# A change to a kernel

A Trainium2 kernel in Tile. Each change is traced through the code before it is run; then its result is given, and at the end why.

## The inputs

From the reference program:

~~~python
D_MODEL = 1024
BATCH = 1
SEQ = 1024
DEPTH = 2
N_A = DEPTH // 2
N_B = DEPTH - N_A
N_VRES = max(N_A - 1, 0)
HEAD_DIM = 64
N_HEADS = D_MODEL // HEAD_DIM
D_FF = 4 * D_MODEL
DECAY_LORA = 64
AAA_LORA = 64
MV_LORA = 32
GATE_LORA = 160
Q_BLOCK = 128
N_MOD = 6
NORM_EPS = 1e-6
GN_EPS = 64e-5
L2_EPS = 1e-12
kernel_name = 'yoco_rwkv7_fox_hybrid'
_drawn_inputs = setup_inputs
def setup_inputs(seed: int = 0) -> dict:
    key = jax.random.key(seed)
    keys = iter(jax.random.split(key, 48))
    f32 = jnp.float32
    def nrm(shape, scale):
        return jax.random.normal(next(keys), shape, f32) * scale
    def unif(shape, lo, hi):
        return jax.random.uniform(next(keys), shape, f32, lo, hi)
    D = D_MODEL
    return {
        'x': nrm((BATCH, SEQ, D), 1.0),
        'c': nrm((BATCH, D), 1.0),
        'mod_w': nrm((DEPTH, D, N_MOD * D), 0.2 * D ** -0.5),
        'mod_b': nrm((DEPTH, N_MOD * D), 0.01),
        'norm_mix_g': 1.0 + nrm((DEPTH, D), 0.02),
        'norm_mlp_g': 1.0 + nrm((DEPTH, D), 0.02),
        'mlp_up': nrm((DEPTH, D, D_FF), D ** -0.5),
        'mlp_down': nrm((DEPTH, D_FF, D), D_FF ** -0.5),
        'rw_mu': unif((N_A, 6, D), 0.0, 1.0),
        'rw_wr': nrm((N_A, D, D), D ** -0.5),
        'rw_wk': nrm((N_A, D, D), D ** -0.5),
        'rw_wv': nrm((N_A, D, D), D ** -0.5),
        'rw_wo': nrm((N_A, D, D), D ** -0.5),
        'rw_w0': unif((N_A, D), -6.0, 0.0),
        'rw_w1': nrm((N_A, D, DECAY_LORA), D ** -0.5),
        'rw_w2': nrm((N_A, DECAY_LORA, D), 0.1 * DECAY_LORA ** -0.5),
        'rw_a0': nrm((N_A, D), 0.1),
        'rw_a1': nrm((N_A, D, AAA_LORA), D ** -0.5),
        'rw_a2': nrm((N_A, AAA_LORA, D), 0.1 * AAA_LORA ** -0.5),
        'rw_g1': nrm((N_A, D, GATE_LORA), D ** -0.5),
        'rw_g2': nrm((N_A, GATE_LORA, D), GATE_LORA ** -0.5),
        'rw_kk': 0.85 + nrm((N_A, D), 0.02),
        'rw_ka': 1.0 + nrm((N_A, D), 0.02),
        'rw_rk': nrm((N_A, N_HEADS, HEAD_DIM), 0.1),
        'rw_lnw': 1.0 + nrm((N_A, D), 0.02),
        'rw_lnb': nrm((N_A, D), 0.01),
        'rw_v0': 1.0 + nrm((N_VRES, D), 0.02),
        'rw_v1': nrm((N_VRES, D, MV_LORA), D ** -0.5),
        'rw_v2': nrm((N_VRES, MV_LORA, D), 0.1 * MV_LORA ** -0.5),
        'kv_norm_g': 1.0 + nrm((D,), 0.02),
        'kv_mod_w': nrm((D, 2 * D), 0.2 * D ** -0.5),
        'kv_mod_b': nrm((2 * D,), 0.01),
        'kv_w': nrm((D, 2 * D + N_HEADS), D ** -0.5),
        'kv_fb': unif((N_HEADS,), 1.0, 5.0),
        'kv_kg': 1.0 + nrm((HEAD_DIM,), 0.02),
        'fx_wqg': nrm((N_B, D, 2 * D), D ** -0.5),
        'fx_qg': 1.0 + nrm((N_B, HEAD_DIM), 0.02),
        'fx_wo': nrm((N_B, D, D), D ** -0.5),
        'final_g': 1.0 + nrm((D,), 0.02),
    }
def setup_inputs(seed=0):
    import zlib
    import numpy as np
    out = dict(_drawn_inputs(seed))
    spreads = {}
    factors = {'norm_mix_g': 2.76,
     'rw_w1': 8.0,
     'rw_w2': 8.0,
     'rw_kk': 4.916,
     'rw_ka': 4.842,
     'rw_lnw': 5.403,
     'rw_lnb': 24.213,
     'kv_norm_g': 8.0,
     'kv_mod_b': 8.0,
     'kv_kg': 8.0,
     'fx_qg': 8.0,
     'final_g': 23.912,
     'norm_mlp_g': 3.259}
    for name, (base, spread) in spreads.items():
        noise = np.random.default_rng([zlib.crc32(name.encode()), seed]).standard_normal(out[name].shape)
        drawn = base * np.exp(spread * noise) if base else spread * noise
        out[name] = __import__('jax').numpy.asarray(drawn.astype(out[name].dtype))
    for name, factor in factors.items():
        out[name] = (out[name] * factor).astype(out[name].dtype)
    return out
~~~

## The kernel

This version passes the check below. Parts that the changes do not touch are left out, as marked.

~~~python
from contextlib import ExitStack
import concourse.bass as bass
import concourse.tile as tile
from concourse import mybir
F32 = mybir.dt.float32
F32R = mybir.dt.float32r
BF16 = mybir.dt.bfloat16
AF = mybir.ActivationFunctionType
ALU = mybir.AluOpType
AX = mybir.AxisListType
PSUM = bass.MemoryType.PSUM
T = 1024
HT = 512
D = 1024
KT = 8
NH = 16
HD = 64
# ... lines 18 to 57 left out
class K:
# ... lines 59 to 64 left out
    def col(self, name, i=0, n=1):
        o = PC[name] + i
        return self.prm[:, o:o + n]
# ... lines 68 to 70 left out
    def t(self):
        return self.tp.tile([128, HT], F32, name="t", tag="t")
# ... lines 73 to 76 left out
    def small(self):
        p, tag, n = self.smalls[self.nsmall % len(self.smalls)]
        self.nsmall += 1
        return p.tile([128, HT], F32, name=tag, tag=tag, bufs=n)
# ... lines 81 to 86 left out
        nc.scalar.copy(out=wh, in_=raw)
# ... lines 88 to 97 left out
    def drain(self, g):
        for _ in g:
            pass
    def beside(self, g, other, n):
        due = 0.0
        while True:
            try:
                next(g)
            except StopIteration as e:
                return e.value
            due += n
            self.take(other, int(due))
            due -= int(due)
    def take(self, g, n):
        for _ in range(n):
            next(g, None)
    def proj(self, hs, src, mts, evac, lead=1):
        mts = list(mts)
        for g in [mts[:lead]] + [[m] for m in mts[lead:]]:
            w = [self.load_w(src(m)) for m in g]
            ps = [[self.bank() for _ in hs] for _ in g]
            for js in ([[j] for j in range(len(hs))] if len(g) > 1 else [range(len(hs))]):
                for k in range(KT):
                    for i in range(len(g)):
                        self.mm3([ps[i][j] for j in js], w[i][0][:, k], w[i][1][:, k], [hs[j] for j in js], k, k == 0, k == KT - 1)
                        yield
            for i, m in enumerate(g):
                for p, h in zip(ps[i], hs):
                    evac(m, h[0], p)
    def split(self, out_h, out_l, src, eng=None):
        self.nc.scalar.copy(out=out_h, in_=src)
# ... lines 129 to 143 left out
        ps = self.small()
# ... lines 145 to 147 left out
    def layer_mod(self, l, j, pool=False):
        o = l * 48 + j * 8
        self.mod(self.ap["modw"][l], j * D, PC[f"modb{l}"] + j * 8, self.md[:, o:o + 8], pool)
    def mdc(self, l, j):
        return self.md[:, l * 48 + j * 8:l * 48 + j * 8 + 8]
    def gains(self, g, sc, out):
        self.nc.vector.scalar_tensor_tensor(out=out, in0=sc, scalar=1.0, in1=g, op0=ALU.add, op1=ALU.mult)
# ... lines 155 to 159 left out
    def rms(self, x, out, direct=False):
        self.drain(self.rms_g(x, out, direct))
    def rms_g(self, x, out, direct=False):
        nc = self.nc
        ps = self.small()
        for k in range(KT):
# ... lines 166 to 169 left out
            else:
                nc.gpsimd.tensor_tensor(out=acc, in0=acc, in1=sq, op=ALU.add)
# ... lines 172 to 174 left out
        nc.scalar.activation(out=out, in_=ps, func=AF.Ln, bias=self.eps)
        nc.scalar.activation(out=out, in_=out, func=AF.Exp, scale=-0.5)
        self.newton(ps, self.eps, out, self.t())
    def normed(self, x, rs, A, sh, hh, hl):
        nc = self.nc
        for k in range(KT):
            t = self.t()
            nc.vector.scalar_tensor_tensor(out=t, in0=x[k], scalar=A[:, k:k + 1], in1=rs, op0=ALU.mult, op1=ALU.mult)
            nc.scalar.activation(out=hh[k], in_=t, func=AF.Identity, bias=sh[:, k:k + 1])
            nc.vector.scalar_tensor_tensor(out=hl[k], in0=t, scalar=sh[:, k:k + 1], in1=hh[k].bitcast(F32), op0=ALU.add, op1=ALU.subtract)
    def pool(self, es, name, bufs=1, side="left", space=None):
        kw = dict(space=space) if space else {}
        return es.enter_context(self.tc.tile_pool(name=name, bufs=bufs, side=side, **kw))
    def run(self, stop=99):
        tc, nc, ap = self.tc, self.nc, self.ap
        V, S = nc.vector, nc.scalar
        with ExitStack() as es:
            cp = self.cp = self.pool(es, "const")
# ... lines 193 to 198 left out
            self.gneps = cp.tile([128, 1], F32, name="gneps")
            V.memset(self.gneps, GN_EPS)
            self.ones_d = cp.tile([128, 128], F32, name="ones_d")
            V.memset(self.ones_d, 1.0 / D)
            self.blk_m = cp.tile([128, 128], F32, name="blk_m")
            V.tensor_scalar(out=self.blk_m, in0=self.cst("blk"), scalar1=1.0 / HD, scalar2=None, op0=ALU.mult)
# ... lines 205 to 209 left out
            S.activation(out=self.cact, in_=self.col("c", 0, 8), func=AF.Tanh, scale=0.5)
            V.tensor_scalar(out=self.cact, in0=self.cact, scalar1=0.5, scalar2=0.5, op0=ALU.mult, op1=ALU.add)
            V.tensor_tensor(out=self.cact, in0=self.cact, in1=self.col("c", 0, 8), op=ALU.mult)
            self.a0h = cp.tile([128, 8], F32, name="a0h")
            V.tensor_scalar(out=self.a0h, in0=self.col("a0", 0, 8), scalar1=0.5, scalar2=None, op0=ALU.mult)
            self.kah = cp.tile([128, 8], F32, name="kah")
            V.tensor_scalar(out=self.kah, in0=self.col("ka", 0, 8), scalar1=0.5, scalar2=None, op0=ALU.mult)
            self.ka1 = cp.tile([128, 8], F32, name="ka1")
            V.tensor_scalar(out=self.ka1, in0=self.col("ka", 0, 8), scalar1=-0.5, scalar2=1.0, op0=ALU.mult, op1=ALU.add)
            self.qg8 = cp.tile([128, 1], F32, name="qg8")
            V.tensor_scalar(out=self.qg8, in0=self.col("qg"), scalar1=-HD ** -0.5, scalar2=None, op0=ALU.mult)
            self.md = cp.tile([128, 112], F32, name="md")
            self.A = cp.tile([128, 40], F32, name="A")
            self.G = cp.tile([128, 32], F32, name="G")
            dr = es.enter_context(tc.tile_pool(name="dram", bufs=1, space=bass.MemoryType.DRAM))
            dt = lambda n, s, d=F32: dr.tile(s, d, name=n)
            for n in ("Rd", "kkd", "kpd", "bd", "VTd", "bvd", "yd", "Gd", "od"):
                setattr(self, n, dt(n, [KT, 128, T]))
            self.Vd = dt("Vd", [T, D])
            self.Qd = [dt(n, [KT, 128, T]) for n in ("Qhd", "Qld")]
            self.K2d = [dt(n, [KT, 128, T]) for n in ("Khd", "Kld")]
            self.V2d = dt("V2d", [NH, 128, 8, 128])
            self.rd = dt("rd", [NH, T])
# ... lines 233 to 239 stand in the diff
            pg = self.pool(es, "pg", space=PSUM)
            self.banks, self.nbank = [(pg, "pj", 2)], 0
# ... lines 242 to 269 stand in the diff
            self.smalls = [(pg, "pms", 1), (px, "pmt", 1)]
            x[1] = self.load_x(self.pool(es, "x1"), 1)
            eh = es.enter_context(ExitStack())
# ... lines 273 to 283 stand in the diff
                    self.layer_mod(1, j)
                    self.take(m1, 40)
                for j in range(2):
                    self.mod(ap["kvmodw"], j * D, PC["kvmodb"] + j * 8, self.md[:, 96 + j * 8:104 + j * 8])
                    self.take(m1, 40)
                for o, j in ((16, 2), (24, 5)):
                    V.tensor_scalar(out=self.G[:, o:o + 8], in0=self.mdc(1, j), scalar1=1.0, scalar2=None, op0=ALU.add)
                self.gains(self.col("nmix1", 0, 8), self.mdc(1, 1), self.A[:, 16:24])
                self.gains(self.col("nmlp1", 0, 8), self.mdc(1, 4), self.A[:, 24:32])
                self.gains(self.col("kvg", 0, 8), self.md[:, 104:112], self.A[:, 32:40])
                self.take(m1, 100)
                rs = self.rs = [xq.tile([128, HT], F32, name=f"rs{j}") for j in range(2)]
                self.rms(x[0], rs[0])
                kv = self.norm_half(x, 0, rs[0], self.A[:, 32:40], self.md[:, 96:104], hp)
                self.drain(m1)
            eg.close()
            for n in self.dbg:
                self.tap(n, getattr(self, n))
            if self.tap_x(x, stop, 3):
                ed.close()
                return
            e3 = es.enter_context(ExitStack())
            hp2 = self.pool(e3, "hp2", 8, side="right")
            q0 = []
            self.phase_kv(x, rs, kv, hp1, lambda: q0.append(self.norm_half(x, 0, rs[0], self.A[:, 16:24], self.mdc(1, 0), hp2)))
            eh.close()
            ex.close()
            if stop <= 4:
                return
            self.phase_fox(x, rs, q0[0], hp, pg)
            e3.close()
            self.phase_out(x, hp, pg, es)
    def norm_half(self, x, j, rs, A, sh, hp):
        hh = [hp.tile([128, HT], F32R, name="hh", tag="hh") for k in range(KT)]
# ... lines 318 to 326 stand in the diff
            for j in range(2):
                for k in range(KT):
                    self.nc.sync.dma_start(out=self.ap["out"][k][:, j * HT:(j + 1) * HT], in_=x[j][k])
        return stop == at
    def load_x(self, pool, j):
        x = [pool.tile([128, HT], F32, name=f"x{j}{k}") for k in range(KT)]
# ... lines 333 to 404 stand in the diff
        w1, a1, g1 = lw
        ps = self.bank()
        for k in range(KT):
            xx = self.shift(h[j][k])
            for w, i, o in ((w1, 1, 0), (a1, 4, 64)):
                nc.tensor.matmul(out=ps[o:o + 64], lhsT=w[:, k], rhs=self.mix(h[j][k], xx, i, k), start=k == 0, stop=k == KT - 1)
                yield
        S.activation(out=self.zt[0:64, s], in_=ps[0:64], func=AF.Tanh)
        S.copy(out=al[:, s], in_=ps[64:128])
# ... lines 414 to 427 stand in the diff
        ident = self.cst("ident")
        j = half
        s = slice(j * HT, (j + 1) * HT)
        def e(n, b=2):
            return ev.tile([128, HT], F32, name=n, tag=n, bufs=b)
        def evac_v(m, j, ps):
            v = e("e0")
            S.copy(out=v, in_=ps)
            nc.sync.dma_start(out=self.VTd[m][:, s], in_=v)
            pt = self.small()
            for i in range(4):
                PE.transpose(out=pt[:, i * 128:(i + 1) * 128], in_=v[:, i * 128:(i + 1) * 128], identity=ident)
            ptv = pt.rearrange("p (g c) -> p g c", c=HD)
            mean = ev.tile([128, 8], F32, name="vm", tag="vm")
            V.tensor_reduce(out=mean, in_=ptv, axis=AX.X, op=ALU.add)
            V.tensor_scalar(out=mean, in0=mean, scalar1=1.0 / HD, scalar2=None, op0=ALU.mult)
            vc = e("e1").rearrange("p (g c) -> p g c", c=HD)
# ... lines 445 to 448 left out
        def evac_r(m, j, ps):
            v = e("e0")
            S.copy(out=v, in_=ps)
            nc.sync.dma_start(out=self.Rd[m][:, s], in_=v)
        def evac_k(m, j, ps):
            kkc = self.col("kk", m)
            a2 = ev.tile([64, 128], F32, name="a2", tag="a2")
            nc.sync.dma_start(out=a2, in_=ap["a2"][m])
            kr, kk, at, kp = e("e0"), e("e1"), e("e2", 1), e("e3", 1)
            S.copy(out=kr, in_=ps)
            S.activation(out=kk, in_=kr, func=AF.Square, scale=kkc)
            pn = self.small()
            PE.matmul(out=pn, lhsT=self.cst("blk"), rhs=kk, start=True, stop=True)
            V.tensor_scalar(out=kk, in0=pn, scalar1=1e-24, scalar2=None, op0=ALU.max)
            pa = self.small()
            PE.matmul(out=pa, lhsT=a2, rhs=al[:, s], start=True, stop=True)
            S.activation(out=at, in_=pa, func=AF.Tanh, scale=0.5, bias=self.a0h[:, m:m + 1])
            S.activation(out=kk, in_=kk, func=AF.Ln)
            S.activation(out=kk, in_=kk, func=AF.Exp, scale=-0.5)
            V.scalar_tensor_tensor(out=kk, in0=kr, scalar=kkc, in1=kk, op0=ALU.mult, op1=ALU.mult)
            S.activation(out=kp, in_=at, func=AF.Identity, scale=self.kah[:, m:m + 1], bias=self.ka1[:, m:m + 1])
            V.tensor_tensor(out=kp, in0=kp, in1=kr, op=ALU.mult)
            V.scalar_tensor_tensor(out=at, in0=at, scalar=1.0, in1=kk, op0=ALU.add, op1=ALU.mult)
# ... lines 472 to 475 left out
        for k in range(KT):
            x = self.mix(h[j][k], self.shift(h[j][k]), mu, k)
            a = xj.tile([128, HT], F32R, name="xh", tag="xh")
            b = xj.tile([128, HT], F32R, name="xl", tag="xl")
# ... lines 480 to 482 left out
        yield from self.proj([(j, hh, hl)], lambda m: ap[w][m], range(KT), evac, lead=2)
# ... lines 484 to 487 left out
    def mix(self, h, xx, j, k):
        o = self.t()
        self.nc.vector.scalar_tensor_tensor(out=o, in0=xx, scalar=self.col("mu", j * 8 + k), in1=h[:, 1:HT + 1], op0=ALU.mult, op1=ALU.add)
        return o
    def phase_wkv(self, es):
        tc, nc, ap = self.tc, self.nc, self.ap
        V, S, G, PE = nc.vector, nc.scalar, nc.gpsimd, nc.tensor
        ident = self.cst("ident")
        H = (slice(0, 64), slice(64, 128))
        C = 8
        W = C * HD
        wp = self.pool(es, "wkv", 2)
        pm = self.pool(es, "pm", space=PSUM)
        def lng(n, shape, bufs=2):
            return wp.tile(shape, F32, name=n, tag=n, bufs=bufs)
        def bank(n, bufs=1):
            return pm.tile([128, 512], F32, name=n, tag=n, bufs=bufs)
        P = lng("P", [128, C, HD + 1], 1)
        V.memset(P[:, :, 0:1], 1.0)
        Dm, Dt = lng("Dm", [128, C, HD], 1), lng("Dt", [128, C, HD], 1)
        for d in (Dm, Dt):
            G.memset(d, 0.0)
        eye = lng("eye", [64, 16, 16], 1)
        G.memset(eye, 0.0)
        G.memset(eye.rearrange("p a b -> p (a b)")[:, 0:256:17], 1.0)
# ... lines 513 to 515 left out
        def each(lhs, rhs, rows=64, r0=0, o0=0, n=64, ps=None):
            ps = ps if ps is not None else bank("pl", 2)
            for c in range(C):
                for e in range(2):
                    b, o = e * 64 + r0, e * 64 + o0
                    PE.matmul(out=ps[o:o + rows, c * n:(c + 1) * n], lhsT=lhs(b, c), rhs=rhs(b, c), start=True, stop=True)
                if c == 3 and n == 64:
                    yield
            yield
            return ps[:, 0:C * n].rearrange("p (c t) -> p c t", t=n)
        def early(u, w):
            j, p = divmod(u, KT)
            ts = slice(j * W, (j + 1) * W)
            w2 = lng("w2", [65, 128])
            nc.sync.dma_start(out=w2, in_=ap["w2"][p])
            ar = lng("ar", [128, 2, C, HD], 3)
            bk = lng("bk", [128, 2, C, HD])
            for dst, src in ((ar[:, 0], self.kkd), (bk[:, 0], self.bd), (bk[:, 1], self.kpd), (ar[:, 1], self.Rd)):
                nc.sync.dma_start(out=dst.rearrange("p c t -> p (c t)"), in_=src[p][:, ts])
            sg, Pi = lng("sg", [128, W], 1), lng("Pi", [128, W], 1)
# ... lines 536 to 542 stand in the diff
            ps = bank("pe")
            for i in range(4):
                PE.matmul(out=ps[:, i * 128:(i + 1) * 128], lhsT=sg[:, i * 128:(i + 1) * 128], rhs=self.cst("tri64"), start=True, stop=True)
            yield
            S.activation(out=P[:, :, 1:], in_=c3(ps), func=AF.Exp, scale=-DECAY)
            S.activation(out=Pi, in_=ps, func=AF.Exp, scale=DECAY)
            pc = lng("pc", [128, C], 3)
            G.tensor_copy(out=pc, in_=P[:, :, HD])
            V.scalar_tensor_tensor(out=bk[:, 0], in0=bk[:, 0], scalar=0.5, in1=c3(Pi), op0=ALU.mult, op1=ALU.mult)
            V.scalar_tensor_tensor(out=ar[:, 0], in0=ar[:, 0], scalar=-1.0, in1=P[:, :, 0:64], op0=ALU.mult, op1=ALU.mult)
            lb = lng("lb", [128, C, HD])
            ps = yield from each(lambda b, c: bk[b:b + 64, 0, c], lambda b, c: ar[b:b + 64, 0, c], ps=bank("pe"))
            V.tensor_tensor(out=lb, in0=ps, in1=mask[:, :, 0:64].broadcast_to([128, C, HD]), op=ALU.mult)
            nc.sync.dma_start(out=self.Ld[u], in_=lb)
            kr = lng("kr", [128, W], 1)
            G.tensor_tensor(out=c3(kr), in0=bk[:, 1], in1=ar[:, 1], op=ALU.mult)
            V.tensor_tensor(out=bk[:, 1], in0=bk[:, 1], in1=c3(Pi), op=ALU.mult)
            V.tensor_tensor(out=ar[:, 1], in0=ar[:, 1], in1=P[:, :, 1:], op=ALU.mult)
            lblk = lng("lblk", [64, 16, 16], 1)
# ... lines 562 to 565 left out
            ti = lng("ti", [64, 2, 16, 16], 1)
            tm = lng("tm", [64, 128], 1)
            t16 = ti[:, 0]
            V.tensor_copy(out=t16, in_=eye)
            for s in range(15):
# ... lines 571 to 573 left out
                V.tensor_tensor(out=t16[:, s + 1:, :m], in0=t16[:, s + 1:, :m], in1=t3, op=ALU.add)
            V.tensor_copy(out=ti[:, 1], in_=t16.rearrange("p a b -> p b a"))
            nc.sync.dma_start(out=self.T16d[u].rearrange("i q f -> q i f"), in_=ti.rearrange("p i a b -> p i (a b)"))
            rk = lng("rk", [128, 128], 1)
            V.tensor_scalar(out=rk, in0=self.cst("blk"), scalar1=self.col("rk", p), scalar2=None, op0=ALU.mult)
            bv = lng("bv", [128, W], 1)
            nc.sync.dma_start(out=bv, in_=self.VTd[p][:, ts])
            ps = bank("pe")
            PE.matmul(out=ps, lhsT=rk, rhs=kr, start=True, stop=True)
            yield
            V.tensor_tensor(out=bv, in0=ps, in1=bv, op=ALU.mult)
            nc.sync.dma_start(out=self.bvd[p][:, ts], in_=bv)
            w.update(ar=ar, bk=bk, lb=lb, pc=pc)
        def late(u, w):
            j, p = divmod(u, KT)
            ts = slice(j * W, (j + 1) * W)
# ... lines 590 to 596 left out
            v = lng("v", [128, C, HD])
            for e in range(2):
                nc.sync.dma_start(out=v[H[e]], in_=self.Vd[ts, p * 128 + e * 64:p * 128 + (e + 1) * 64].rearrange("(c s) d -> s c d", s=64))
            lm, mb = lng("lm", [128, C, 2, HD]), lng("mb", [128, C, HD])
# ... lines 601 to 615 left out
            G.tensor_tensor(out=l16, in0=lb, in1=m16, op=ALU.mult)
            x1 = lng("x1", [128, C, HD], 1)
            tt = lng("tt", [128, C, HD])
            ta = lng("ta", [128, C, 32], 1)
            x2 = lng("x2", [128, C, 32], 1)
            ps = yield from each(lambda b, c: l16[b:b + 64, c], lambda b, c: Dm[b:b + 64, c])
            S.copy(out=x1, in_=ps)
            ps = yield from each(lambda b, c: Dt[b:b + 32, c, 0:32], lambda b, c: x1[b:b + 32, c, 0:32], rows=32, n=32)
            ps2 = yield from each(lambda b, c: x1[b:b + 64, c], lambda b, c: Dt[b:b + 64, c])
            for e in range(2):
                r = slice(e * 64, e * 64 + 32)
                V.tensor_tensor(out=ta[r], in0=ps[r], in1=Dm[r, :, 0:32], op=ALU.add)
            V.tensor_tensor(out=tt, in0=ps2, in1=Dt, op=ALU.add)
            ps = yield from each(lambda b, c: lb[b:b + 32, c, 32:64], lambda b, c: ta[b:b + 32, c], rows=32, o0=32, n=32)
            for e in range(2):
                r = slice(e * 64 + 32, e * 64 + 64)
                S.copy(out=x2[r], in_=ps[r])
            ps = yield from each(lambda b, c: x2[b:b + 32, c], lambda b, c: tt[b:b + 32, c, 32:64], rows=32, r0=32, n=32)
            for e in range(2):
                r = slice(e * 64, e * 64 + 32)
                S.copy(out=tt[r, :, 32:64], in_=ps[r])
            w.update(v=v, lm=lm, mb=mb, bt=bt, kt=kt, tt=tt)
        def chain(u, w):
            j, p = divmod(u, KT)
            ar, v, lm, mb, bt, kt, tt, pc = (w[n] for n in ("ar", "v", "lm", "mb", "bt", "kt", "tt", "pc"))
            yp = bank("py")
            st = sp = None
            if j:
                st = self.sv[:, p]
                sp = lng("sp", [128, HD])
                G.tensor_scalar(out=sp, in0=st, scalar1=pc[:, 0:1], scalar2=None, op0=ALU.mult)
            def both(ps, lhs, rhs, start, stop):
                for e in range(2):
                    ins = PE.matmul(out=ps[H[e]], lhsT=lhs[H[e]], rhs=rhs[H[e]], start=start, stop=stop)
                return ins
            for c in range(C):
                first, last = j == 0 and c == 0, j == 1 and c == C - 1
# ... lines 653 to 656 left out
                xs = lng("xs", [128, HD])
                yield ins, S.copy(out=xs, in_=ps)
                ps = bank("pq")[:, 0:HD]
                ins = both(ps, tt[:, c], xs, True, True)
                us = lng("us", [128, HD])
                yield ins, V.tensor_copy(out=us, in_=ps)
                old, ins2 = st, None
                if not last:
                    ps = bank("pq")[:, 0:HD]
                    both(ps, kt[:, c], v[:, c], True, False)
                    both(ps, bt[:, c], us, False, True)
                    st = lng("st", [128, HD], 3) if c + 1 < C else self.sv[:, p]
                    if first:
                        ins2 = V.tensor_scalar(out=st, in0=ps, scalar1=pc[:, c:c + 1], scalar2=None, op0=ALU.mult)
                    else:
                        ins2 = V.scalar_tensor_tensor(out=st, in0=ps, scalar=pc[:, c:c + 1], in1=sp, op0=ALU.mult, op1=ALU.add)
                    if c + 1 < C:
                        sp = lng("sp", [128, HD])
                        G.tensor_scalar(out=sp, in0=st, scalar1=pc[:, c + 1:c + 2], scalar2=None, op0=ALU.mult)
                y = yp[:, c * HD:(c + 1) * HD]
                if not first:
# ... lines 678 to 686 stand in the diff
                g[2] += g[1]
# ... lines 688 to 706 stand in the diff
                        ins = next(ch, None)
                    if ins is None:
                        break
                    with ExitStack() as ea:
                        for i in ins:
                            if i is not None and self.GATE:
# ... lines 713 to 749 stand in the diff
        return j, hh, hl
    def residual(self, x, gain):
        def evac(m, j, ps):
            self.nc.vector.scalar_tensor_tensor(out=x[j][m], in0=ps, scalar=gain[:, m:m + 1], in1=x[j][m], op0=ALU.mult, op1=ALU.add)
        return evac
    def out_fox(self, x, j, hp):
        hh, hl = [], []
        for k in range(KT):
            t = self.t()
            self.nc.sync.dma_start(out=t, in_=self.od[k][:, j * HT:(j + 1) * HT])
            hh.append(hp.tile([128, HT], F32R, name="hh", tag="hh"))
            hl.append(hp.tile([128, HT], F32R, name="hl", tag="hl"))
            self.split(hh[k], hl[k], t)
        yield from self.proj([(j, hh, hl)], lambda m: self.ap["fwo"][m], range(KT), self.residual(x, self.G[:, 16:24]))
    def mlp(self, x, l, js, hp, md):
        nc, ap = self.nc, self.ap
        hs = []
        for j in js:
            rs = md.tile([128, HT], F32, name="mr", tag="mr", bufs=2)
            yield from self.rms_g(x[j], rs)
            hs.append(self.norm_half(x, j, rs, self.A[:, 8 + 16 * l:16 + 16 * l], self.mdc(l, 3), hp))
        gain = self.G[:, 8 + 16 * l:16 + 16 * l]
        mid = {}
        def up(c):
            def evac(m, j, ps):
                h = mid[m, j] = md.tile([128, HT], F32R, name="mh", tag="mh"), md.tile([128, HT], F32R, name="ml", tag="ml")
                r = md.tile([128, HT], F32, name="mr", tag="mr", bufs=2)
                nc.scalar.activation(out=r, in_=ps, func=AF.Relu)
                nc.vector.tensor_tensor(out=r, in0=r, in1=r, op=ALU.mult)
                self.split(*h, r)
            yield from self.proj(hs, lambda m: ap["up"][l][m], range(c * 2, c * 2 + 2), evac, lead=2 if c == 0 else 1)
        def down(c):
            ms = [[(j, [mid[c * 2 + k, j][0] for k in range(2)], [mid[c * 2 + k, j][1] for k in range(2)]) for j in js]][0]
            evac = self.residual(x, gain)
            for q in range(2):
                wh, wl = self.load_w(ap["down"][l][c * 2 + q], (128, 2, 4, 128))
                for i in range(4):
                    ps = [self.bank() for _ in js]
                    for k in range(2):
                        self.mm3(ps, wh[:, k, i], wl[:, k, i], ms, k, k == 0, k == 1)
                        yield
                    for j, p in zip(js, ps):
                        evac(q * 4 + i, j, p)
        yield from up(0)
        for c in range(1, 16):
            yield from up(c)
            yield from down(c - 1)
        yield from down(15)
    def evac_norm(self, ev, dst, gain, n):
        nc = self.nc
        V, S, PE = nc.vector, nc.scalar, nc.tensor
        st = []
        def f(m, j, ps):
            sq = ev.tile([128, HT], F32, name="sq", tag="sq")
            S.activation(out=sq, in_=ps, func=AF.Square)
            pn = self.small()
            PE.matmul(out=pn, lhsT=self.blk_m, rhs=sq, start=True, stop=True)
            st.append((m, j, ps, pn, ev.tile([128, HT], F32, name="rn", tag="rn"), sq))
            if len(st) < n:
                return
            for m, j, ps, pn, rn, sq in st:
                S.activation(out=rn, in_=pn, func=AF.Ln, bias=self.eps)
# ... lines 812 to 822 left out
    def query(self, hs, ev):
        nc = self.nc
        norm = self.evac_norm(ev, self.Qd, self.qg8, 1)
# ... lines 826 to 833 left out
    def phase_kv(self, x, rs, kv, hp1, q0):
        tc, nc, ap = self.tc, self.nc, self.ap
        V, S, PE = nc.vector, nc.scalar, nc.tensor
        ident = self.cst("ident")
        with ExitStack() as es:
            ev = self.pool(es, "evq", 2)
            self.rms(x[1], rs[1])
            def er(n, b=2):
                return ev.tile([128, HT], F32R, name=n, tag=n, bufs=b)
            norm = self.evac_norm(ev, self.K2d, self.col("kg"), 2)
# ... lines 844 to 858 left out
            hs = [kv, self.norm_half(x, 1, rs[1], self.A[:, 32:40], self.md[:, 96:104], hp1)]
# ... lines 860 to 908 left out
            self.drain(g)
    def phase_fox(self, x, rs, q0, hp, pg):
        q1 = self.norm_half(x, 1, rs[1], self.A[:, 16:24], self.mdc(1, 0), hp)
        with ExitStack() as ea:
            wp = self.pool(ea, "att0", 2)
            ev = self.pool(ea, "evq2", 2)
# ... lines 915 to 923 left out
            self.drain(q)
    def phase_out(self, x, hp, pg, es):
        with ExitStack() as em:
            md = self.pool(em, "mid1", 3, side="right")
# ... lines 928 to 930 left out
            m0 = first()
# ... lines 932 to 938 left out
            hp1 = self.pool(es, "hp1", 8)
            md1 = self.pool(es, "mid2", 6)
            self.take(m0, self.NF)
            self.drain(self.out_fox(x, 1, hp1))
            m1 = self.mlp(x, 1, (1,), hp1, md1)
            self.take(m1, 2)
            self.drain(m0)
        self.take(m1, 100)
        self.phase_final(x, 0)
        self.drain(m1)
# ... lines 949 to 953 left out
    def attend(self, half, wp, psa):
        tc, nc = self.tc, self.nc
        V, S, G, PE = nc.vector, nc.scalar, nc.gpsimd, nc.tensor
# ... lines 957 to 988 left out
                o = psa.tile([128, 512], F32, name="ps", tag="ps", bufs=2)
# ... lines 990 to 1075 left out
    def phase_final(self, x, j):
        nc = self.nc
        rs = self.rs[j]
# ... lines 1079 to 1142 left out
~~~

## The check

Each version is built for the chip and then run in the instruction-level simulator with its race detector on. The run must end, and the outputs must be finite and agree with the reference within bounds. A version can fail by a data race, a semaphore race, a deadlock, NaN or inf, wrong values, a read of memory that it has not written, or a refusal by the build. The simulator fills memory that was never written with NaN and refuses most reads of bytes that still belong to an earlier tile. Tile gives a tile its slot at its first write; tiles of one tag take their slots in the order in which the code first writes them, while other ready work may be reordered; a deadlock over slots is found when the kernel is built.

## Change 1, to the kernel above

~~~diff
--- before.py
+++ after.py
@@ -233,7 +233,7 @@
             self.Fd = dt("Fd", [NH, 2, T])
             self.Ld = dt("Ld", [2 * KT, 128, 8, HD])
             self.T16d = dt("T16d", [2 * KT, 2, 64, 256])
-            self.gad = dt("gad", [160, T])
+            self.gad = dt("gad", [128, T])
             self.tp = self.pool(es, "tmp", 4)
             self.wp = self.pool(es, "wring", 3)
             self.weng = nc.gpsimd
@@ -242,28 +242,36 @@
             self.smalls, self.nsmall = [(pg, "pms", 1)], 0
             er = es.enter_context(ExitStack())
             zp = self.pool(er, "zp")
-            self.zt = zp.tile([65, T], F32, name="zt")
+            self.zt = zp.tile([128, T], F32, name="zt")
             self.sv = zp.tile([128, KT, HD], F32, name="sv")
-            self.phase_rwkv(stop)
+            el = es.enter_context(ExitStack())
+            dense = self.phase_rwkv(stop, el)
+            if stop <= 1:
+                return
+            units = self.phase_wkv(er)
+            e1 = es.enter_context(ExitStack())
+            ed = es.enter_context(ExitStack())
+            eg = es.enter_context(ExitStack())
+            x = [None, None]
+            wo = lambda m: ap["wo"][m]
+            def beside():
+                yield from dense
+                el.close()
+                while self.ngated < KT:
+                    yield
+                self.xq = self.pool(e1, "x0", side="right")
+                x[0] = self.load_x(self.xq, 0)
+                self.hp = self.pool(ed, "hp", 8, side="right")
+                self.mid = self.pool(eg, "mid", 3, side="right")
+                hs = self.gated(0, self.hp)
+                yield from self.proj([hs], wo, range(KT), self.residual(x, self.G[:, 0:8]), lead=2)
+                yield from self.mlp(x, 0, (0,), self.hp, self.mid)
+            m0 = beside()
+            units(m0)
+            xq, hp, md = self.xq, self.hp, self.mid
+            er.close()
             if stop <= 2:
                 return
-            e1 = es.enter_context(ExitStack())
-            x = [None, None]
-            xq = self.pool(e1, "x0", side="right")
-            x[0] = self.load_x(xq, 0)
-            ed = es.enter_context(ExitStack())
-            hp = self.pool(ed, "hp", 8, side="right")
-            eg = es.enter_context(ExitStack())
-            gp = self.pool(eg, "gp", 2, side="right")
-            md = self.pool(eg, "mid", 3, side="right")
-            def beside():
-                hs = yield from self.gated(0, hp, gp)
-                yield from self.proj([hs], lambda m: ap["wo"][m], range(KT), self.residual(x, self.G[:, 0:8]), lead=2)
-                yield from self.mlp(x, 0, (0,), hp, md)
-            m0 = beside()
-            self.units(range(8, 16), m0, self.NB)
-            self.wkv.close()
-            er.close()
             ex = es.enter_context(ExitStack())
             px = self.pool(ex, "px", space=PSUM)
             self.banks = [(pg, "pj", 2)] * 2 + [(px, "pk", 4)] * 4
@@ -273,11 +281,12 @@
             hp1 = self.pool(eh, "hp1", 8)
             with ExitStack() as e2:
                 self.mp = self.pool(e2, "mp")
-                gp1 = self.pool(e2, "gp1", 2)
-                hs = self.beside(self.gated(1, hp1, gp1), m0, 2)
-                self.drain(self.proj([hs], lambda m: ap["wo"][m], range(KT), self.residual(x, self.G[:, 0:8]), lead=2))
+                hs = self.gated(1, hp1)
+                self.take(m0, self.ND[0])
+                self.drain(self.proj([hs], wo, range(KT), self.residual(x, self.G[:, 0:8]), lead=2))
                 m1 = self.mlp(x, 0, (1,), hp1, md)
                 self.take(m1, 2)
+                self.take(m0, self.ND[1])
                 self.drain(m0)
                 self.take(m1, 40)
                 for j in range(6):
@@ -318,9 +327,12 @@
         hl = [hp.tile([128, HT], F32R, name="hl", tag="hl") for k in range(KT)]
         self.normed(x[j], rs, A, sh, hh, hl)
         return j, hh, hl
-    NA = 1.5
-    NW = (3, 2)
-    NB = 2.6
+    NA = 1.55
+    NW = (2, 2)
+    NB = 2.5
+    NC = 0.8
+    NG = 0.25
+    ND = (16, 40)
     GATE = True
     def tap_x(self, x, stop, at):
         if stop == at:
@@ -333,72 +345,65 @@
         for k in range(KT):
             self.nc.sync.dma_start(out=x[k], in_=self.ap["xT"][k][:, j * HT:(j + 1) * HT])
         return x
-    def phase_rwkv(self, stop):
+    def phase_rwkv(self, stop, es):
         tc, nc, ap = self.tc, self.nc, self.ap
         V, S, G = nc.vector, nc.scalar, nc.gpsimd
-        with ExitStack() as es:
-            hp1 = self.pool(es, "h1", side="right")
-            ev = self.pool(es, "ev", 2, side="right")
-            xj = self.pool(es, "xj", 8, side="right")
-            al = hp1.tile([64, T], F32, name="al")
-            lw = [hp1.tile([128, KT, n], F32, name=f"lw{n}{i}") for i, n in enumerate((64, 64, 160))]
-            h = [None, [hp1.tile([128, HT + 1], F32, name=f"hb{k}") for k in range(KT)]]
-            with ExitStack() as eh, ExitStack() as ep:
-                hp0 = self.pool(eh, "h0", side="right")
-                self.mp = self.pool(eh, "mp", side="right")
-                pa = self.pool(ep, "pa", space=PSUM)
-                banks = self.banks
-                self.banks = banks * 2 + [(pa, "pk", 4)] * 4
-                h[0] = [hp0.tile([128, HT + 1], F32, name=f"ha{k}") for k in range(KT)]
-                xp = self.pool(ep, "xin")
-                x = [self.load_x(xp, 0), None]
-                for t, n in zip(lw, ("w1", "a1", "g1")):
-                    nc.gpsimd.dma_start(out=t, in_=ap[n])
-                rs = [xp.tile([128, HT], F32, name=f"rs{j}") for j in range(2)]
-                def norm(j):
-                    for k in range(KT):
-                        if j == 0:
-                            G.memset(h[0][k][:, 0:1], 0.0)
-                        else:
-                            G.tensor_copy(out=h[1][k][:, 0:1], in_=h[0][k][:, HT:HT + 1])
-                        t = self.t()
-                        V.scalar_tensor_tensor(out=t, in0=x[j][k], scalar=self.A[:, k:k + 1], in1=rs[j], op0=ALU.mult, op1=ALU.mult)
-                        S.activation(out=h[j][k][:, 1:], in_=t, func=AF.Identity, bias=self.mdc(0, 0)[:, k:k + 1])
-                G.memset(self.zt[64:65], 1.0)
-                self.rms(x[0], rs[0], True)
-                self.layer_mod(0, 1)
-                self.gains(self.col("nmix0", 0, 8), self.mdc(0, 1), self.A[:, 0:8])
-                self.layer_mod(0, 0)
-                norm(0)
-                x[1] = self.load_x(xp, 1)
-                self.drain(self.stream(h, 0, 0, xj, ev, al))
-                self.rms(x[1], rs[1])
-                norm(1)
-                self.layer_mod(0, 2)
-                self.drain(self.lora(h, 0, lw, al))
-                self.layer_mod(0, 3)
-                self.drain(self.stream(h, 0, 1, xj, ev, al))
-                for j in (4, 5):
-                    self.layer_mod(0, j)
-                V.tensor_scalar(out=self.G[:, 0:8], in0=self.mdc(0, 2), scalar1=1.0, scalar2=None, op0=ALU.add)
-                V.tensor_scalar(out=self.G[:, 8:16], in0=self.mdc(0, 5), scalar1=1.0, scalar2=None, op0=ALU.add)
-                self.gains(self.col("nmlp0", 0, 8), self.mdc(0, 4), self.A[:, 8:16])
-                self.banks = banks
-                k0 = self.stream(h, 0, 2, xj, ev, al)
-                self.take(k0, 17)
-            if stop <= 1:
-                return
-            self.wkv = ExitStack()
-            self.units = self.phase_wkv(self.wkv)
-            def beside():
-                yield from k0
-                yield from self.stream(h, 1, 0, xj, ev, al)
-                yield from self.lora(h, 1, lw, al)
-                for i in (1, 2):
-                    yield from self.stream(h, 1, i, xj, ev, al)
-            g = beside()
-            self.units(range(8), g, self.NA)
-            self.drain(g)
+        hp1 = self.pool(es, "h1", side="right")
+        ev = self.pool(es, "ev", 2, side="right")
+        xj = self.pool(es, "xj", 8, side="right")
+        al = hp1.tile([64, T], F32, name="al")
+        lw = [hp1.tile([128, KT, n], F32, name=f"lw{n}{i}") for i, n in enumerate((64, 64, 160))]
+        h = [None, [hp1.tile([128, HT + 1], F32, name=f"hb{k}") for k in range(KT)]]
+        with ExitStack() as eh, ExitStack() as ep:
+            hp0 = self.pool(eh, "h0", side="right")
+            self.mp = self.pool(eh, "mp", side="right")
+            pa = self.pool(ep, "pa", space=PSUM)
+            banks = self.banks
+            self.banks = banks * 2 + [(pa, "pk", 4)] * 4
+            h[0] = [hp0.tile([128, HT + 1], F32, name=f"ha{k}") for k in range(KT)]
+            xp = self.pool(ep, "xin")
+            x = [self.load_x(xp, 0), None]
+            for t, n in zip(lw, ("w1", "a1", "g1")):
+                nc.gpsimd.dma_start(out=t, in_=ap[n])
+            rs = [xp.tile([128, HT], F32, name=f"rs{j}") for j in range(2)]
+            def norm(j):
+                for k in range(KT):
+                    if j == 0:
+                        G.memset(h[0][k][:, 0:1], 0.0)
+                    else:
+                        G.tensor_copy(out=h[1][k][:, 0:1], in_=h[0][k][:, HT:HT + 1])
+                    t = self.t()
+                    V.scalar_tensor_tensor(out=t, in0=x[j][k], scalar=self.A[:, k:k + 1], in1=rs[j], op0=ALU.mult, op1=ALU.mult)
+                    S.activation(out=h[j][k][:, 1:], in_=t, func=AF.Identity, bias=self.mdc(0, 0)[:, k:k + 1])
+            G.memset(self.zt[64:65], 1.0)
+            self.rms(x[0], rs[0], True)
+            self.layer_mod(0, 1)
+            self.gains(self.col("nmix0", 0, 8), self.mdc(0, 1), self.A[:, 0:8])
+            self.layer_mod(0, 0)
+            norm(0)
+            x[1] = self.load_x(xp, 1)
+            self.drain(self.stream(h, 0, 0, xj, ev, al))
+            self.rms(x[1], rs[1])
+            norm(1)
+            self.layer_mod(0, 2)
+            self.drain(self.lora(h, 0, lw, al))
+            self.layer_mod(0, 3)
+            self.drain(self.stream(h, 0, 1, xj, ev, al))
+            for j in (4, 5):
+                self.layer_mod(0, j)
+            V.tensor_scalar(out=self.G[:, 0:8], in0=self.mdc(0, 2), scalar1=1.0, scalar2=None, op0=ALU.add)
+            V.tensor_scalar(out=self.G[:, 8:16], in0=self.mdc(0, 5), scalar1=1.0, scalar2=None, op0=ALU.add)
+            self.gains(self.col("nmlp0", 0, 8), self.mdc(0, 4), self.A[:, 8:16])
+            self.banks = banks
+            k0 = self.stream(h, 0, 2, xj, ev, al)
+            self.take(k0, 17)
+        def beside():
+            yield from k0
+            yield from self.stream(h, 1, 0, xj, ev, al)
+            yield from self.lora(h, 1, lw, al)
+            for i in (1, 2):
+                yield from self.stream(h, 1, i, xj, ev, al)
+        return beside()
     def lora(self, h, j, lw, al):
         nc, S = self.nc, self.nc.scalar
         s = slice(j * HT, (j + 1) * HT)
@@ -414,14 +419,14 @@
         ps = [self.bank() for _ in range(2)]
         for k in range(KT):
             xg = self.mix(h[j][k], self.shift(h[j][k]), 5, k)
-            for p, o, n in ((ps[0], 0, 128), (ps[1], 128, 32)):
-                nc.tensor.matmul(out=p[0:n], lhsT=g1[:, k, o:o + n], rhs=xg, start=k == 0, stop=k == KT - 1)
+            for p, o, n in ((ps[0], 0, 128), (ps[1][96:128], 128, 32)):
+                nc.tensor.matmul(out=p, lhsT=g1[:, k, o:o + n], rhs=xg, start=k == 0, stop=k == KT - 1)
                 yield
-        for p, o, n in ((ps[0], 0, 128), (ps[1], 128, 32)):
-            g = self.t()
-            S.activation(out=g[0:n], in_=p[0:n], func=AF.Tanh, scale=0.5)
-            nc.gpsimd.tensor_scalar(out=g[0:n], in0=g[0:n], scalar1=0.5, scalar2=0.5, op0=ALU.mult, op1=ALU.add)
-            nc.sync.dma_start(out=self.gad[o:o + n, s], in_=g[0:n])
+        g = self.t()
+        for a, p in ((g, ps[0]), (self.zt[96:128, s], ps[1][96:128])):
+            S.activation(out=a, in_=p, func=AF.Tanh, scale=0.5)
+            nc.gpsimd.tensor_scalar(out=a, in0=a, scalar1=0.5, scalar2=0.5, op0=ALU.mult, op1=ALU.add)
+        nc.sync.dma_start(out=self.gad[:, s], in_=g)
     def stream(self, h, half, which, xj, ev, al):
         nc, ap = self.nc, self.ap
         V, S, PE = nc.vector, nc.scalar, nc.tensor
@@ -536,7 +541,7 @@
             ps = bank("pe")
             for i in range(4):
                 t = ts.start + i * 128
-                PE.matmul(out=ps[:, i * 128:(i + 1) * 128], lhsT=self.zt[:, t:t + 128], rhs=w2, start=True, stop=True)
+                PE.matmul(out=ps[:, i * 128:(i + 1) * 128], lhsT=self.zt[0:65, t:t + 128], rhs=w2, start=True, stop=True)
             yield
             S.activation(out=sg, in_=ps, func=AF.Tanh, scale=0.5)
             G.tensor_scalar(out=sg, in0=sg, scalar1=0.5, scalar2=0.5, op0=ALU.mult, op1=ALU.add)
@@ -678,9 +683,36 @@
                     both(y, old, ar[:, 1, c], True, False)
                 both(y, v[:, c], lm[:, c, 1], first, False)
                 yield both(y, us, mb[:, c], False, True), ins2
-            yc = lng("yc", [128, W], 1)
-            S.copy(out=yc, in_=yp)
-            nc.sync.dma_start(out=self.yd[p][:, j * W:(j + 1) * W], in_=yc)
+            w["y"] = y = lng("y", [128, W])
+            S.copy(out=y, in_=yp)
+        gate_a = {}
+        self.ngated = 0
+        def gate(u, w):
+            j, p = divmod(u, KT)
+            s = slice(j * W, (j + 1) * W)
+            y, bv, rs = w["y"], self.t(), self.t()
+            if p == 0:
+                gate_a[j] = lng("ga", [128, W], 1)
+                nc.sync.dma_start(out=gate_a[j], in_=self.gad[:, s])
+            g2 = lng("g2", [128, 2, 128], 1)
+            nc.sync.dma_start(out=g2[:, 0], in_=ap["g2"][p][0:128])
+            nc.sync.dma_start(out=g2[96:128, 1], in_=ap["g2"][p][128:160])
+            nc.sync.dma_start(out=bv, in_=self.bvd[p][:, s])
+            S.activation(out=rs, in_=y, func=AF.Square)
+            ps = self.small()
+            PE.matmul(out=ps, lhsT=self.blk_m, rhs=rs, start=True, stop=True)
+            yield
+            S.activation(out=rs, in_=ps, func=AF.Ln, bias=self.gneps)
+            S.activation(out=rs, in_=rs, func=AF.Exp, scale=-0.5)
+            V.scalar_tensor_tensor(out=y, in0=y, scalar=self.col("lnw", p), in1=rs, op0=ALU.mult, op1=ALU.mult)
+            V.scalar_tensor_tensor(out=y, in0=y, scalar=self.col("lnb", p), in1=bv, op0=ALU.add, op1=ALU.add)
+            ps = self.small()
+            PE.matmul(out=ps, lhsT=g2[:, 0], rhs=gate_a[j], start=True, stop=False)
+            PE.matmul(out=ps, lhsT=g2[96:128, 1], rhs=self.zt[96:128, s], start=False, stop=True)
+            yield
+            V.tensor_tensor(out=y, in0=y, in1=ps, op=ALU.mult)
+            nc.sync.dma_start(out=self.yd[p][:, s], in_=y)
+            self.ngated += 1
         ws = [{} for _ in range(2 * KT)]
         def step(gens):
             for g in gens:
@@ -688,19 +720,19 @@
                 while g[2] >= 1:
                     g[2] -= 1
                     next(g[0], None)
-        def units(us, beside, n):
-            if us[0] == 0:
-                self.drain(early(0, ws[0]))
-                self.drain(late(0, ws[0]))
-                self.drain(early(1, ws[1]))
-            for u in us:
+        def units(beside):
+            self.drain(early(0, ws[0]))
+            self.drain(late(0, ws[0]))
+            self.drain(early(1, ws[1]))
+            last = iter(())
+            for u in range(2 * KT):
                 def prep():
                     if u + 1 < 2 * KT:
                         yield from late(u + 1, ws[u + 1])
                     if u + 2 < 2 * KT:
                         yield from early(u + 2, ws[u + 2])
                 pg = prep()
-                gens = [[pg, 1.1, 0.0], [beside, n, 0.0]]
+                gens = [[pg, 1.1, 0.0], [last, self.NG, 0.0], [beside, self.NA if u < 6 else self.NC if u < 8 else self.NB, 0.0]]
                 ch = chain(u, ws[u])
                 while True:
                     with tc.high_priority():
@@ -713,37 +745,15 @@
                                 ea.enter_context(tc.issue_after(i.ins))
                         step(gens)
                 self.drain(pg)
-                ws[u] = None
+                self.drain(last)
+                last = gate(u, ws[u])
+            self.drain(last)
         return units
-    def gated(self, j, hp, gp):
-        tc, nc, ap = self.tc, self.nc, self.ap
-        V, S, PE = nc.vector, nc.scalar, nc.tensor
-        s = slice(j * HT, (j + 1) * HT)
-        ga = gp.tile([128, HT], F32, name="ga", tag="ga", bufs=1)
-        gb = gp.tile([32, HT], F32, name="gb", tag="gb", bufs=1)
-        nc.sync.dma_start(out=ga, in_=self.gad[0:128, s])
-        nc.sync.dma_start(out=gb, in_=self.gad[128:160, s])
+    def gated(self, j, hp):
         hh, hl = [], []
         for k in range(KT):
-            g2a, g2b = (gp.tile([r, 128], F32, name=n, tag=n) for r, n in ((128, "g2a"), (32, "g2b")))
-            nc.sync.dma_start(out=g2a, in_=ap["g2"][k][0:128])
-            nc.sync.dma_start(out=g2b, in_=ap["g2"][k][128:160])
-            t, bv, rs = self.t(), self.t(), self.t()
-            nc.sync.dma_start(out=t, in_=self.yd[k][:, s])
-            nc.sync.dma_start(out=bv, in_=self.bvd[k][:, s])
-            S.activation(out=rs, in_=t, func=AF.Square)
-            ps = self.small()
-            PE.matmul(out=ps, lhsT=self.blk_m, rhs=rs, start=True, stop=True)
-            yield
-            S.activation(out=rs, in_=ps, func=AF.Ln, bias=self.gneps)
-            S.activation(out=rs, in_=rs, func=AF.Exp, scale=-0.5)
-            V.scalar_tensor_tensor(out=t, in0=t, scalar=self.col("lnw", k), in1=rs, op0=ALU.mult, op1=ALU.mult)
-            V.scalar_tensor_tensor(out=t, in0=t, scalar=self.col("lnb", k), in1=bv, op0=ALU.add, op1=ALU.add)
-            ps = self.small()
-            PE.matmul(out=ps, lhsT=g2a, rhs=ga, start=True, stop=False)
-            PE.matmul(out=ps, lhsT=g2b, rhs=gb, start=False, stop=True)
-            yield
-            V.tensor_tensor(out=t, in0=t, in1=ps, op=ALU.mult)
+            t = self.t()
+            self.nc.sync.dma_start(out=t, in_=self.yd[k][:, j * HT:(j + 1) * HT])
             hh.append(hp.tile([128, HT], F32R, name="hh", tag="hh"))
             hl.append(hp.tile([128, HT], F32R, name="hl", tag="hl"))
             self.split(hh[k], hl[k], t)
~~~

### Trace

1. Diff in order.
 - `gad` shrinks to `[128, T]`; `zt` grows to `[128, T]`.
 - `run` takes a generator `dense` from `phase_rwkv(stop, el)`, opens `x0`, `hp` and `mid` inside `beside`, and calls `units(m0)` once.
 - `gated(1)` becomes a plain call, with `take(m0, …)` after it; the constants NA, NW, NB, NC, NG, ND change.
 - `phase_rwkv` is re-indented onto `el`.
 - `lora` puts the last 32 gate rows on partitions 96:128 of `ps[1]` and `zt`.
 - `early` reads `zt[0:65]`.
 - The chain's `yc` becomes `y` (2 slots); a new `gate` uses `ga`, `g2`, two `t` and tag `pms`.
 - `units` runs u = 0..15 with three generators.
 - `gated` only loads and splits `yd`.

2. `lora` operands. `ps[1][96:128]` takes `g1[:, k, 128:160]`: K=128, M=32, N=512, one bank, output start 96. The Trainium skill's TensorE page allows output starts at 0/32/64/96. `late` already writes a 32-row output at 96 (`o0=32`, e=1). Tanh reads 32 PSUM partitions and writes `zt[96:128, s]`; GpSimd then works in SBUF only. `(g, ps[0])` covers all 128 rows before the store to `gad`. Each row 0:160 keeps one owner.

3. Unwritten bytes of `zt`. Rows 0:64 come from Tanh, row 64 from `G.memset(self.zt[64:65], 1.0)`, rows 96:128 from `lora`; rows 65:95 never. Do readers touch 65:95? `early` reads `zt[0:65, t:t+128]` and `gate` reads `zt[96:128, s]`. Neither does. In `g2`, plane 0 is full and plane 1 has only 96:128 written, which is all that is read.

4. The gate matmul pair. `lhsT=g2[:, 0]`, K=128, start; then `g2[96:128, 1]` with `zt[96:128, s]`, K=32 on row group 96, both operands at the same partitions, M=128, stop. The PSUM page warns about different row tiles writing one bank at once. Here the first matmul occupies all four row groups, group 3 included, so the second cannot run beside it, and matmuls complete in program order. The accumulation covers 160 gate rows, as before.

5. Does the prep read half 1 before `beside` has traced its writes? A chain unit yields three times per chunk, so 24 steps. `early(8)` is traced in unit 6 after `late(7)`, and reads `kkd[0]`, `kpd[0]`, `bd[0]`, `Rd[0]`, `zt` and `VTd[0]` of half 1. `proj` yields 16 for its first pair and 8 for each of six more: 64. If the left-out lines of `stream` add no yield, `k0` has 47 left, stream 0 has 64, `lora` 16+16, stream 1 64, and pair 0 of stream 2 is evacuated when the 16th yield resumes: about 224 resumes. Six units at 1.55 give 144×1.55 = 223. In unit 6 `late(7)` has at least seven visible yields at 1.1, so six or more steps at 0.8 add five: 228. The former 1.5 gave 216 plus 1.5 per step, which is 225 at six steps; the two agree at about ten steps. The margin is small but stays positive. `early(9)` uses the same pair. `early(10)` needs 232 and comes in unit 8, after 223+38 = 261. The last pair, 271, falls in unit 8, well before `early(15)` in unit 13. Left-out yields could shift this.

6. Gate data. `bvd[p]` is written by `early(u)`, traced before chain u; `gad` half 0 by the drained `lora(h, 0)`, half 1 by resume about 143, long before `gate(8)` in unit 9. `gate_a[j]` is filled at p == 0, and its single slot passes to j=1 after gate 7's matmul was traced. `w["y"]` is written after the chain's last yield, before `last = gate(u, ws[u])`.

7. `ngated`. It is set to 0 when `phase_wkv` is called. At 0.25 a gate gets six resumes in 24 steps and needs three; `drain(last)` covers the rest. Gate 7 finishes in unit 8, so `beside` leaves its loop there. All eight `yd` halves are traced before `gated(0)` loads them, and the pools `xq`, `hp`, `mid` exist well before `units` returns. For half 1, `drain(last)` after unit 15 precedes `gated(1)`.

8. Slots. `pms` has one slot, shared by `gate` and `beside`, and `gate` yields between write and read. A stream's `pn` written in between waits for the gate's Ln, which needs only the gate's own matmul. The second gate `ps` comes after the last uses of `rs` and `bv`, so a `beside` tile holding `pms` and wanting a `t` is not blocked by them: `gate` holds at most two of four `t` slots. `lora` holds `xx` and a mix across yields, two more; the next mix waits only for a matmul. The `mlp` norm holds an unprinted number of `t` across its yields, but needs from the `gate` beside it only the `pms` and `t` slots. `y` with two slots: the copy at the end of unit u+2 waits for gate u, drained at u+1. The `issue_after` edges point at chain instructions traced earlier. No cycle appears.

9. Pool order. `el.close()` releases the right side after `dense` ends, then `x0`, `hp`, `mid` open there. On the left `wkv` then `zp` close with `er`, and nothing left-side is open above them by then. PSUM `pm` closes before `px` opens. The `zt` readers are all traced before `er.close()`.

10. Space. During the dense streams the `wkv` pool loses 2 KiB (`yc`) and gains `y` 4, `ga` 2 and `g2` 1: net +5 KiB per partition beside `h1`, `ev`, `xj`. `zt` costs the same per partition. Constants and weight-ring shapes are left out, so the total cannot be formed. Later, `gp`'s removal offsets the growth.

11. Values. Square, `blk_m` mean, Ln/Exp, gains, `bv` and gate product are the old `gated` formulas in the same order, applied per unit; `gated` then splits the product.

12. Forecast. No fault follows from the printed lines. The riskiest new access is `early(8)` reading half 1 under the changed pacing, closed by 223 resumes before unit 6 plus those beside `late(7)`. The remaining risks are the extra 5 KiB and unprinted yields. A pass is the likelier result.

Verdict before the run: it passes the check (chance of passing: 77 in 100).

### Result

The version passed the check.

## Why change 1 passed

A near version produced NaN or inf:

~~~text
NonfiniteError: yd_97 has 65536 nan elements, 100%
~~~

From that version to this one:

~~~diff
--- before.py
+++ after.py
@@ -258,4 +258,6 @@
                 yield from dense
                 el.close()
+                while self.ngated < KT:
+                    yield
                 self.xq = self.pool(e1, "x0", side="right")
                 x[0] = self.load_x(self.xq, 0)
@@ -328,5 +330,6 @@
     NA = 1.55
     NW = (2, 2)
-    NB = 2.3
+    NB = 2.5
+    NC = 0.8
     NG = 0.25
     ND = (16, 40)
@@ -684,4 +687,5 @@
             S.copy(out=y, in_=yp)
         gate_a = {}
+        self.ngated = 0
         def gate(u, w):
             j, p = divmod(u, KT)
@@ -709,4 +713,5 @@
             V.tensor_tensor(out=y, in0=y, in1=ps, op=ALU.mult)
             nc.sync.dma_start(out=self.yd[p][:, s], in_=y)
+            self.ngated += 1
         ws = [{} for _ in range(2 * KT)]
         def step(gens):
@@ -728,5 +733,5 @@
                         yield from early(u + 2, ws[u + 2])
                 pg = prep()
-                gens = [[pg, 1.1, 0.0], [last, self.NG, 0.0], [beside, self.NA if u < 6 else self.NB, 0.0]]
+                gens = [[pg, 1.1, 0.0], [last, self.NG, 0.0], [beside, self.NA if u < 6 else self.NC if u < 8 else self.NB, 0.0]]
                 ch = chain(u, ws[u])
                 while True:
~~~

The easiest place to break is the load of `self.yd` in `gated(0)`. `beside` traces it and `gate` traces the stores. The code decides: dependencies follow the order in which instructions are traced, so a load traced before its store reads unwritten DRAM, which the simulator fills with NaN.

`while self.ngated < KT` holds `beside` until `self.ngated += 1` has followed all eight half-0 stores.

With 24 steps per unit, `dense` needs about 272 resumes if left-out lines add no yields. In the near version six units give 6 × 37 = 222. Unit 6 at 2.3 supplies the other 50 by step 22. By then gate 5 has stored, but `yd[6]` and `yd[7]` have not. The message's 65536 elements are 128 × 512, one half of one head pair's `yd`; likely one of those two.

The new rates `NC` and `NB` alone would not suffice (not run): units 6 and 7 give 38, so 260, and `dense` ends at step 5 of unit 8, while gate 7 at 0.25 makes its third resume, the storing one, at step 12. The new loop spins across that gap.

On a chip. No chip run of this version is shown, and a pass in the simulator leaves that open.

The trace in hindsight. Step 7 decided it: `beside` leaves its loop after gate 7 and "All eight `yd` halves are traced before `gated(0)` loads them".
False in step 5: "144×1.55 = 223" and "223+38 = 261". Each unit rebuilds its list with `0.0`, so the fraction is lost: 6 × 37 = 222, and 222 + 38 = 260. "add five: 228" at six steps is four, so 226. Its "last pair, 271" is one short: by the count that gives 224 and 232, the last tile is evacuated at resume 272. "the two agree at about ten steps" is false too: from 222, the old and new pacing agree at eight or nine steps.
Step 12 repeats "223"; it is 222.
`early(8)` still holds: seven steps beside `late(7)` give 227 against 224.
Steps 5 and 10 rested on left-out yields and shapes; the pass of the check settles both.

To carry over. When a change lets one interleaved generator load a DRAM buffer that another stores, check that every store comes earlier in trace order, by a counter, a drain, or a count of the resumes per unit with the fraction that each restart discards.
